# A change to a kernel

A Trainium2 kernel in raw Bass. Each change is traced through the code before it is run; then its result is given, and at the end why.

## The inputs

From the reference program:

~~~python
D_MODEL = 1024
BATCH = 1
SEQ = 512
DEPTH = 2
N_MIXERS = 2
D_FF = 2816
EPS = 1e-6
A_HEADS = 4
A_DK = 128
A_DV = 256
A_QK = A_HEADS * A_DK
A_V = A_HEADS * A_DV
A_CONV = 4
A_CHUNK = 64
A_PROJ = 2 * A_QK + 2 * A_V + 2 * A_HEADS
B_HEADS = 4
B_DH = 128
B_DV = 2 * B_DH
B_QK = B_HEADS * 2 * B_DH
B_V = B_HEADS * B_DV
B_PROJ = 2 * B_QK + B_V
ROPE_THETA = 500000.0
ROPE_DIM = B_DH // 4
Q_BLOCK = 128
N_A = (DEPTH + 1) // 2
N_B = DEPTH // 2
kernel_name = "hybrid_mlstm_diffattn_macaron_adaln"
_drawn_inputs = setup_inputs
def setup_inputs(seed: int = 0) -> dict:
    key = jax.random.key(seed)
    ks = jax.random.split(key, 24)
    f32 = jnp.float32
    def nrm(k, shape, scale):
        return jax.random.normal(k, shape, f32) * scale
    x = nrm(ks[0], (BATCH, SEQ, D_MODEL), 1.0)
    c = nrm(ks[1], (BATCH, D_MODEL), 1.0)
    offs = jax.random.randint(ks[2], (BATCH, 1), 0, 1024, dtype=jnp.int32)
    positions = (offs + jnp.arange(SEQ, dtype=jnp.int32)[None, :]).astype(jnp.int32)
    ada_w = nrm(ks[3], (DEPTH, D_MODEL, 9 * D_MODEL), 0.3 * D_MODEL ** -0.5)
    ada_base = jnp.zeros((DEPTH, 3, 3, D_MODEL), f32).at[:, :, 2, :].set(1.0)
    ada_b = (ada_base + nrm(ks[4], (DEPTH, 3, 3, D_MODEL), 0.02)).reshape(DEPTH, 9 * D_MODEL)
    norm_g = 1.0 + nrm(ks[5], (DEPTH, 3, D_MODEL), 0.02)
    ffn_w13 = nrm(ks[6], (DEPTH, 2, D_MODEL, 2 * D_FF), D_MODEL ** -0.5)
    ffn_w2 = nrm(ks[7], (DEPTH, 2, D_FF, D_MODEL), D_FF ** -0.5)
    a_w_in = nrm(ks[8], (N_A, D_MODEL, A_PROJ), D_MODEL ** -0.5)
    a_conv_w = nrm(ks[9], (N_A, A_CONV, 2 * A_QK), A_CONV ** -0.5)
    a_conv_b = nrm(ks[10], (N_A, 2 * A_QK), 0.02)
    i_bias = nrm(ks[11], (N_A, A_HEADS), 0.1)
    f_bias = jnp.linspace(3.0, 6.0, A_HEADS, dtype=f32)[None, :] + nrm(ks[12], (N_A, A_HEADS), 0.1)
    a_b_if = jnp.concatenate([i_bias, f_bias], axis=-1)
    a_norm_g = 1.0 + nrm(ks[13], (N_A, A_V), 0.02)
    a_w_out = nrm(ks[14], (N_A, A_V, D_MODEL), A_V ** -0.5)
    b_w_in = nrm(ks[15], (N_B, D_MODEL, B_PROJ), D_MODEL ** -0.5)
    b_lam = nrm(ks[16], (N_B, 4, B_DH), 0.1)
    b_norm_g = 1.0 + nrm(ks[17], (N_B, B_DV), 0.02)
    b_w_out = nrm(ks[18], (N_B, B_V, D_MODEL), B_V ** -0.5)
    final_g = 1.0 + nrm(ks[19], (D_MODEL,), 0.02)
    return {"x": x, "c": c, "positions": positions, "ada_w": ada_w, "ada_b": ada_b,
            "norm_g": norm_g, "ffn_w13": ffn_w13, "ffn_w2": ffn_w2,
            "a_w_in": a_w_in, "a_conv_w": a_conv_w, "a_conv_b": a_conv_b, "a_b_if": a_b_if,
            "a_norm_g": a_norm_g, "a_w_out": a_w_out,
            "b_w_in": b_w_in, "b_lam": b_lam, "b_norm_g": b_norm_g, "b_w_out": b_w_out,
            "final_g": final_g}
def setup_inputs(seed=0):
    import zlib
    import numpy as np
    out = dict(_drawn_inputs(seed))
    spreads = {}
    factors = {'a_conv_b': 8.0, 'a_norm_g': 12.773, 'b_norm_g': 23.937, 'final_g': 7.907}
    for name, (base, spread) in spreads.items():
        noise = np.random.default_rng([zlib.crc32(name.encode()), seed]).standard_normal(out[name].shape)
        drawn = base * np.exp(spread * noise) if base else spread * noise
        out[name] = __import__('jax').numpy.asarray(drawn.astype(out[name].dtype))
    for name, factor in factors.items():
        out[name] = (out[name] * factor).astype(out[name].dtype)
    return out
~~~

## The kernel

This version passes the check below. Parts that the changes do not touch are left out, as marked.

~~~python
import math
from contextlib import ExitStack
import numpy as np
import concourse.bass as bass
from concourse import mybir
F32 = mybir.dt.float32
F32R = mybir.dt.float32r
I32 = mybir.dt.int32
ALU = mybir.AluOpType
ACT = mybir.ActivationFunctionType
AX = mybir.AxisListType
P = 128
D = 1024
S = 512
FF = 2816
KT = D // P
FT = FF // P
ST = S // P
HEADS = 4
# ... lines 20 to 23 left out
LAYERS = 2
SUBS = 3 * LAYERS
# ... lines 26 to 72 left out
O_B_OUT = more_uses(O_B, 2 * HEADS, 2 * HEADS)
O_F3 = more_uses(O_B_OUT, 1, 1)
O_FFN = (O_F0, O_F1, O_F2, O_F3)
N_FFN = (0, 2, 3, 5)
SQUARES = (KT + 1, KT + 4, KT + 1, KT + 1, KT + 4, KT + 1)
SQ_BASE = tuple(sum(SQUARES[:r]) for r in range(SUBS))
ADD_BASE = tuple(SQ_BASE[r] + r for r in range(SUBS))
Q_F0 = 0
Q_A = Q_F0 + KT
# ... lines 82 to 84 left out
Q_B = Q_F2 + 2 * KT
Q_B_OUT = Q_B + 2 * KT
Q_F3 = Q_B_OUT + KT
Q_RESULT = Q_F3 + 2 * KT
Q_IN = (Q_F0, Q_A, Q_F1, Q_F2, Q_B, Q_F3, Q_RESULT)
HALVES = tuple(SQ_BASE[r] - KT * r for r in range(SUBS))
QK_TILE = tuple(8 * (r % 4 // 2) + 2 * (r // 4) + r % 2 for r in range(16))
H2 = S // 2
# ... lines 93 to 99 stand in the diff
COLS = {}
_n = 0
for _name, _w in (("ada_b", SLICES * KT), ("norm_g", SUBS * KT), ("final_g", KT),
# ... lines 103 to 115 left out
def build_trunk(nc, x_rows, c_row, cols, gate_bias, rope_rows, positions, ada, w13, w2, wa, wb, out):
    ctx = ExitStack()
    with ctx:
        def sem(name):
            return ctx.enter_context(nc.semaphore(name))
# ... lines 121 to 129 left out
        h_hi = place("h_hi", [P, KT, S], F32R)
        h_lo = place("h_lo", [P, KT, S], F32R)
# ... lines 132 to 134 left out
        mod = at("mod", [P, KT, S], F32, arena_home + 8192)
        w_hi = [place(f"w_hi{i}", [P, 1024], F32R) for i in range(SLOTS)]
        w_lo = [place(f"w_lo{i}", [P, 1024], F32R) for i in range(SLOTS)]
        buf = [place(f"buf{i}", [P, S]) for i in range(2)]
# ... lines 139 to 146 left out
        region = top[0]
        g_hi = place("g_hi", [P, FT, S], F32R)
        g_lo = place("g_lo", [P, FT, S], F32R)
        region_end = top[0]
        col = place("col", [P, N_COLS])
        ada_v = place("ada_v", [P, SLICES, KT])
# ... lines 153 to 158 left out
        scale_col = place("scale_col", [P, KT])
        gate_col = place("gate_col", [P, KT])
        ones = place("ones", [P, P])
# ... lines 162 to 183 left out
        def carve(parts, start, end):
            made = []
            for name, shape in parts:
                made.append(at(name, shape, F32, start))
                start += int(np.prod(shape[1:])) * 4
            assert start <= end, (parts, start - end)
            return made
        early_ada, x_tok, raw2, raw3 = carve(
            [("early_ada", [P, KT, EARLY, 1024]), ("x_tok", [P, ST, D]), ("raw2", [P, 1024]), ("raw3", [P, 1024])],
            region, region_end)
        early_raw = (raw2, raw3)
        ada_early = carve([("ada_early0", [P, 1024]), ("ada_early1", [P, 1024])], region + 65536, region_end)
        T1, T3, T2, T4 = range(4)
        t_home = ((x_home + 8192, x_home + 12288), (sq_home, sq_home + 4096), (x_home, x_home + 4096),
                  (ada_region, ada_region + 4096))
# ... lines 199 to 207 stand in the diff
        a_wt = carve([("a_wt0", [P, 1280]), ("a_wt1", [P, 1280])], ada_region, region)
        y_home = (ada_region, region + 16384)
        y_hi = [at(f"y_hi{i}", [P, S], F32R, y_home[i]) for i in range(2)]
        y_lo = [at(f"y_lo{i}", [P, S], F32R, y_home[i] + 2048) for i in range(2)]
        b_qk, b_v, b_o, b_at0, b_at1, b_rot, b_tmp = carve(
            [("b_qk", [P, 16, S]), ("b_v", [P, ST, 1024]), ("b_o", [P, 8, S]),
             ("b_at0", [P, ST, S]), ("b_at1", [P, ST, S]),
             ("b_rot", [ROPE_DIM, S]), ("b_tmp", [ROPE_DIM, S])], region, region_end)
        b_at = (b_at0, b_at1)
        b_p0, b_p1 = carve([("b_p0", [P, 2, S]), ("b_p1", [P, 2, S])], ada_region, region)
        b_p = (b_p0, b_p1)
        b_cos, b_sin, trig_a, trig_b = carve(
# ... lines 220 to 224 left out
        stats = ctx.enter_context(nc.psum_tensor("stats", [P, 2, S], F32))
        stat, aux = stats[:, 0, :], stats[:, 1, :]
# ... lines 227 to 242 left out
        src_ready = sem("src_ready")
        act_hi_ready = sem("act_hi_ready")
        act_lo_ready = sem("act_lo_ready")
        g_hi_ready = sem("g_hi_ready")
        g_lo_ready = sem("g_lo_ready")
        full_ready = sem("full_ready")
# ... lines 249 to 297 left out
        neg_m_loaded = sem("neg_m_loaded")
        exp_m_loaded = sem("exp_m_loaded")
        diag_ready = sem("diag_ready")
# ... lines 301 to 306 stand in the diff
        a_sq_ready = sem("a_sq_ready")
        a_pair_ready = sem("a_pair_ready")
        a_ss_done = sem("a_ss_done")
# ... lines 310 to 331 left out
        stored = sem("stored")
# ... lines 333 to 335 left out
        def read_out(eng, T, n):
            eng.wait_ge(acc_free[n % 4], T[n % 4] + n // 4 + 1)
        OPENING, EVEN = (0, 0, 2, 5, 8), (0, 2, 4, 6, 8)
        def tiles_of(tiles, n, cuts):
            return tiles[cuts[n]:cuts[n + 1]]
        def right_sum(t):
# ... lines 342 to 348 stand in the diff
        def ada_place(sl, k):
            if sl in PLAIN_SLICES:
                return (sl - EARLY) * KT + k
# ... lines 352 to 357 left out
        def tok(half):
            return slice(half * H2, (half + 1) * H2)
        def head_bank(h, d):
            return outp[:, d, :] if h == HEADS - 1 else (stat, aux)[d][:, :]
        def mean_bank(half):
            return aux[:, 0:H2] if half == 0 else stat[:, H2:S]
# ... lines 364 to 379 left out
        def _(sp):
            def load_unit(u, src, n=1024, after=None):
                base, more = u
                if 2 <= base < 4:
                    sp.dma_start(early_raw[base - 2][:, :], src).then_inc(early_raw_loaded[base - 2], 16)
                    return
                if base in (4, 5):
                    sp.wait_ge(lo_ready, base - 4 + 1)
                elif after is not None:
                    sp.wait_ge(lo_ready, after)
                elif base > 5:
                    sp.wait_ge(lo_ready, base + more - RAWS + 1)
                sp.dma_start(raw[base % RAWS][:, 0:n], src).then_inc(raw_loaded[base % RAWS], 16)
            def load_ada(sl, k):
                a = ada_place(sl, k)
                if a >= 4:
                    sp.wait_ge(ada_used, a - 3)
                elif a >= 2:
                    sp.wait_ge(x_turned, KT)
                    sp.wait_ge(x_tok_summed, ST)
# ... lines 400 to 406 left out
            def ffn_fast(p):
                B, W, n = U_FAST[p], W_FFN[p], N_FFN[p]
                def store_x(half):
                    sp.wait_ge(src_ready, Q_IN[n] + KT * (half + 1 if p else 1))
                    sp.dma_start(x_copy[:, :, tok(half)], x[:, :, tok(half)]).then_inc(x_stored, 16)
                def load_pair(j):
                    for part, buffer in enumerate(fast_raw(j)):
                        if j == 0:
                            sp.wait_ge(lo_ready, B - (B - 1 - buffer) % RAWS)
                        elif j == 1:
                            sp.wait_ge(t_lo_ready, 4 * (p + 1))
                        else:
                            sp.wait_ge(lo_ready, B + FAST_SLOTS * (j - 2) + 3)
                        sp.dma_start(raw[buffer], w13[p * N13 + 2 * (PLAIN[p] + j) + part])\
                          .then_inc(raw_loaded[buffer], 16)
                if p == 0:
# ... lines 423 to 429 stand in the diff
                            store_x(1)
                    for m in range(2 * PLAIN[p] - 4, 2 * PLAIN[p]):
                        load13(p, m)
# ... lines 433 to 445 left out
                sp.wait_ge(unit_done, W)
                sp.dma_start(x[:, :, :], x_copy).then_inc(x_loaded, 16)
                if p == 2:
                    sp.wait_ge(product_made, FAST_BEFORE[p] + FAST[p])
                    sp.dma_start(pos_i[:, :], positions.broadcast_to([ROPE_DIM, S])).then_inc(pos_loaded, 16)
# ... lines 451 to 460 left out
            sp.dma_start(col[:, :], cols).then_inc(col_loaded, 16)
# ... lines 462 to 464 left out
            for k in range(KT):
                if k < 4:
                    load13(0, k)
                sp.dma_start(early_ada[:, k, :, :], ada[k:k + KT + 1:KT].rearrange("u p n -> p u n"))\
                  .then_inc(early_loaded[k], 16)
            ffn_fast(0)
            def spread_row(n, row, dst, ready, loaded):
                sp.wait_ge(ready, 1)
                sp.dma_start(row_copy[n], rows[:, row, :]).then_inc(row_stored, 16)
                sp.wait_ge(row_stored, 16 * (n + 1))
                sp.dma_start(dst[:, :, :], row_copy[n].unsqueeze(0).broadcast_to([P, HEADS, S])).then_inc(loaded, 16)
            for u in range(UNITS_A):
                load_unit((U_A + u, 0), wa[u])
                if u == 14:
                    spread_row(0, 4, neg_m, m_rows_ready, neg_m_loaded)
                if u == 18:
                    spread_row(1, 6, exp_m, em_row_ready, exp_m_loaded)
            sp.wait_ge(av_done, HEADS)
            sp.dma_start(cond[:, :], c_row.broadcast_to([P, D])).then_inc(c_loaded, 16)
            ffn_fast(1)
            ffn_fast(2)
            with sp.Fori(0, UNITS_B // 4) as i:
                for k in range(4):
# ... lines 488 to 498 stand in the diff
            pool.memset(mask_st[:, :], 0.0).then_inc(pool_step, 1)
            pool.memset(mask_ts[:, :], 0.0).then_inc(pool_step, 1)
            pool.memset(ones[:, :], 1.0).then_inc(pool_consts, 1)
# ... lines 502 to 522 left out
        def _(pe):
# ... lines 524 to 538 left out
            def first_group(U, T, n):
# ... lines 540 to 545 left out
                for half in range(2):
                    together = 3 if half else 2
                    for k in range(KT):
                        pe.wait_ge(act_lo_ready, Q_IN[n] + 8 * half + k + 1)
# ... lines 550 to 562 left out
            def out_product(U, T, q, s, k, early=()):
                pe.wait_ge(act_lo_ready, q + k + 1)
# ... lines 565 to 599 left out
            def opening_group():
                def product(s, k):
# ... lines 602 to 604 left out
                    pe.wait_ge(act_lo_ready, k + 1)
# ... lines 606 to 625 left out
            def seven_products(p, j, more=0):
                B, F, T = U_FAST[p] + FAST_SLOTS * j, FAST_BEFORE[p], T_FFN[p]
# ... lines 628 to 668 left out
            def ffn(p):
                U, T, W = U_FFN[p], T_FFN[p], W_FFN[p]
# ... lines 671 to 728 left out
            def mixer_a():
                U, T = U_A, T_A
# ... lines 731 to 734 left out
                unit(U + 8, 0, aux[:, :])
                v_half(U + 9, T, 8)
                pe.wait_ge(m_rows_ready, 1)
                for j in range(ST):
                    last = pe.transpose(stat[:, 4 * j:4 * j + 4], rows[:, 2, j * P:(j + 1) * P],
                                        ident[0:HEADS, 0:HEADS])
                last.then_inc(u_turned, 1)
                v_half(U + 13, T, 12)
                def o_tile(t):
# ... lines 744 to 747 left out
                    unit(U + 17 + t, 0, stat[:, :])
                def scores(h):
                    for j in range(ST):
                        take_acc(T, 16 + 4 * h + j)
# ... lines 752 to 767 stand in the diff
                                             start=j == 0, stop=j == ST - 1)
                    last.then_inc(av_done, 1)
                def head_sum(h, bank):
                    pe.wait_ge(a_pair_ready, h + 1)
                    for j in range(ST):
                        last = pe.matmul(bank[:, ST * h + j:ST * h + j + 1],
                                         a_qk[:, h, j * P:(j + 1) * P], ones[:, 0:1], start=True, stop=True)
                    last.then_inc(a_ss_done, 1)
                def spread_inverse(h, bank):
                    pe.wait_ge(a_inv_ready, h + 1)
                    pe.matmul(bank, ones[:, :], neg_m[:, h, :], start=True, stop=True)\
# ... lines 779 to 802 left out
                pe.wait_ge(den_read, 4)
# ... lines 804 to 823 left out
            def mixer_b():
                U, T = U_B, T_B
# ... lines 826 to 916 left out
            pe.matmul(aux[:, 0:2], ones[:, :], lam_mul[:, :], start=True, stop=True).then_inc(lam_sum_done, 1)
# ... lines 918 to 931 left out
            pe.matmul(aux[:, :], ones[:, :], rstd[:, :], start=True, stop=True).then_inc(rstd_spread, 2)
# ... lines 933 to 939 left out
        def _(act):
# ... lines 941 to 950 left out
            def split_high(q, k, t=slice(0, S), bias=None, dst=None):
                act.wait_ge(src_ready, q + 1)
                if bias is None:
                    ins = act.activation(h_hi[:, k, t] if dst is None else dst, buf[k % 2][:, t], ACT.Copy)
                else:
                    ins = act.activation(h_hi[:, k, t], modulated_home(q, k)[:, t], ACT.Identity,
                                         bias=bias[:, k:k + 1])
                ins.then_inc(act_hi_ready, 1)
# ... lines 959 to 962 left out
            def norm(n, U, last_square, mixer=False):
# ... lines 964 to 977 left out
                for k in range(KT):
                    split_high(Q_IN[n] + KT + k, k, tok(1), ada_v[:, 3 * n, :])
# ... lines 980 to 982 left out
            def gate_of(p, f):
# ... lines 984 to 987 left out
                act.activation(buf[j][:, :], acc[:, 2 * j, :], ACT.Silu).then_inc(acc_free[2 * j], 1)
            def product_high(p, f):
                j = f % 2
                act.wait_ge(acc_free[2 * j + 1], T_FFN[p][2 * j + 1] + f // 2 + 1)
                act.activation(g_hi[:, f, :], buf[j][:, :], ACT.Copy).then_inc(g_hi_ready, 1)
            def fast_pairs(p):
                B, W, F, c = U_FAST[p], W_FFN[p], FAST_BEFORE[p], PLAIN[p] - 4
                def full_modulated(ks):
                    for k in ks:
                        act.wait_ge(act_lo_ready, Q_IN[N_FFN[p]] + KT + k + 1)
                        act.activation(mod[:, k, :], mod[:, k, :], ACT.Identity,
                                       bias=ada_v[:, 3 * N_FFN[p], k:k + 1]).then_inc(full_ready, 1)
                def right_high(i):
                    t = (T1, T3, T2, T4)[i]
                    act.wait_ge(t_summed, 4 * p + i + 1)
                    if t in (T1, T2):
# ... lines 1004 to 1023 left out
                def fast_gate(j):
                    act.wait_ge(unit_done, B + FAST_SLOTS * (j + 1))
                    act.wait_ge(g_lo_ready, FT * p + PLAIN[p] + j - 1)
                    act.activation(buf[j % 2][:, :].rearrange("p (a s) -> p a s", a=2), gate_halves(j), ACT.Silu)\
                       .then_inc(gate_made, 1)
                def fast_high(j):
                    act.wait_ge(product_made, F + j + 1)
                    act.activation(g_hi[:, PLAIN[p] + j, :], buf[j % 2][:, :], ACT.Copy).then_inc(g_hi_ready, 1)
                U = U_FFN[p] + 2 * c
                high_part(U + 4)
                gate_of(p, c)
                high_part(U + 5)
                product_high(p, c)
                if p:
                    full_modulated(range(KT // 2))
                gate_of(p, c + 1)
                high_part(U + 6)
                product_high(p, c + 1)
                if p:
                    full_modulated(range(KT // 2, KT))
                high_part(U + 7)
                for i in range(4):
                    right_high(i)
                gate_of(p, c + 2)
                for n in range(2):
                    factor_high(0, n)
# ... lines 1050 to 1115 left out
            def mixer_a():
                U, T = U_A, T_A
                for t in range(8):
                    high_part(U + t + 4)
                    read_out(act, T, t)
                    act.activation(a_qk[:, t, :], buf[t % 2][:, :], ACT.Silu).then_inc(a_qk_ready, 1)
# ... lines 1122 to 1127 left out
                act.activation(rows[:, 6, :], rows[:, 5, :], ACT.Ln, bias=1.0).then_inc(f_log_ready, 1)
                def o_gate(t):
                    act.wait_ge(unit_done, U + 17 + t + 1)
                    act.activation(a_o[:, t, :], stat[:, :], ACT.Tanh, scale=0.5).then_inc(a_o_ready, 1)
                def decays(h):
                    act.wait_ge(diag_ready, h + 1)
                    if h >= 2:
                        act.wait_ge(av_done, h - 1)
                    for j in range(ST):
                        u = u_col[:, 4 * j + h:4 * j + h + 1]
                        o = WT_OFF[j]
                        ins = act.activation(a_wt[h % 2][:, o:o + P], buf[h % 2][:, j * P:(j + 1) * P],
                                             ACT.Exp, bias=u)
                        if j < ST - 1:
                            ins = act.activation(a_wt[h % 2][:, o + P:o + S - j * P],
                                                 neg_m[:, h, (j + 1) * P:S], ACT.Exp, bias=u)
                    ins.then_inc(decay_ready, 1)
# ... lines 1145 to 1154 left out
                def keep_factor(h, bank):
                    act.wait_ge(a_inv_spread, h + 1)
                    act.activation(exp_m[:, h, :], bank, ACT.Copy).then_inc(a_factor_ready, 1)
# ... lines 1158 to 1186 left out
                act.wait_ge(av_done, 4)
# ... lines 1188 to 1209 left out
            def mixer_b():
                U, T = U_B, T_B
# ... lines 1212 to 1234 left out
                def exps(n):
# ... lines 1236 to 1240 left out
                    for c in range(2):
                        act.activation(b_p[n % 2][:, c, 0:(i + 1) * P], acc[:, 2 + c, 0:(i + 1) * P], ACT.Exp,
                                       bias=neg_max[:, n % 2, c:c + 1], accum_out=row_sum[:, n % 2, c:c + 1])\
# ... lines 1244 to 1261 left out
                def keep_factor(h):
                    act.wait_ge(b_inv_spread, h + 1)
                    act.activation(b_qk[:, 9 + 2 * h, :], aux[:, :], ACT.Copy).then_inc(b_factor_ready, 1)
# ... lines 1265 to 1318 left out
            def scale_column(k):
                act.wait_ge(scale_summed, k + 1)
                act.activation(scale_col[:, k:k + 1], early_sum[:, 1, k:k + 1], ACT.Identity,
                               scale=col[:, COLS["norm_g"] + k:COLS["norm_g"] + k + 1],
                               bias=gate_col[:, k:k + 1]).then_inc(scale_made, 1)
            def shift_column(k):
                if k in POOL_SHIFTS:
                    n = POOL_SHIFTS.index(k) + 1
# ... lines 1327 to 1330 left out
                else:
                    act.wait_ge(shift_summed, k + 1 - sum(n < k for n in POOL_SHIFTS))
                act.activation(ada_v[:, 0, k:k + 1], early_sum[:, 0, k:k + 1], ACT.Identity,
                               bias=col[:, COLS["ada_b"] + k:COLS["ada_b"] + k + 1]).then_inc(shift_made, 1)
            def first_split(k):
                act.wait_ge(src_ready, k + 1)
                act.wait_ge(shift_made, k + 1)
                act.activation(h_hi[:, k, :], stat[:, :], ACT.Identity, bias=ada_v[:, 0, k:k + 1])\
                   .then_inc(act_hi_ready, 1)
                act.activation(mod[:, k, :], stat[:, :], ACT.Identity, bias=ada_v[:, 0, k:k + 1])\
                   .then_inc(full_ready, 1)
            high_part(0)
            keep_x(4)
            keep_x(5)
            act.wait_ge(col_loaded, 16)
            act.wait_ge(early_bias, 1)
            scale_column(0)
# ... lines 1348 to 1368 left out
        def _(dve):
            chain = [0]
            def link(ins):
                chain[0] += 1
                ins.then_inc(dve_step, 1)
                dve.wait_ge(dve_step, chain[0])
# ... lines 1375 to 1381 left out
            def lows(q, bias, make, t=slice(0, S)):
                def low(k):
                    dve.wait_ge(act_hi_ready, q + k + 1)
                    hi = h_hi[:, k, t].bitcast(F32)
                    if bias is None:
                        ins = dve.tensor_tensor(h_lo[:, k, t], buf[k % 2][:, t], hi, ALU.subtract)
                    else:
                        ins = dve.scalar_tensor_tensor(out=h_lo[:, k, t], in0=modulated_home(q, k)[:, t],
                                                       scalar=bias[:, k:k + 1], in1=hi,
                                                       op0=ALU.add, op1=ALU.subtract)
# ... lines 1392 to 1399 stand in the diff
            def inverse_rms(n, half):
                dve.wait_ge(std_ready, 2 * n + half + 1)
                dve.reciprocal(rstd[:, tok(half)], rstd[:, tok(half)]).then_inc(rstd_ready, 1)
            def norm(n, U, update=None, add=None, mixer=False):
                dve.wait_ge(ada_ready, 3 * n + 2 - EARLY)
                dve.scalar_tensor_tensor(out=scale_col[:, :], in0=ada_v[:, 3 * n + 1, :], scalar=1.0,
                                         in1=colv("norm_g", n * KT, KT), op0=ALU.add, op1=ALU.mult)\
                   .then_inc(scale_ready, 1)
                def between(k):
# ... lines 1409 to 1412 left out
                    if k == 4:
                        add(4)
                        update(5)
                    if k == 5:
                        add(5)
# ... lines 1418 to 1423 left out
                def modulated(k, half):
# ... lines 1425 to 1430 left out
                    dve.scalar_tensor_tensor(out=modulated_home(Q_IN[n], k)[:, tok(half)], in0=x[:, k, tok(half)],
                                             scalar=scale_col[:, k:k + 1], in1=rstd[:, tok(half)],
                                             op0=ALU.mult, op1=ALU.mult).then_inc(src_ready, 1)
# ... lines 1434 to 1463 left out
            def add_square(r, i, t, more=0):
                dve.wait_ge(sq_done, SQ_BASE[r] + i + 1 + more)
                dve.wait_ge(sq_added, ADD_BASE[r] + i + 1 + more)
                dve.tensor_tensor(sumsq[:, t], sumsq[:, t], sq[:, t], ALU.add).then_inc(sq_added, 1)
            def ada_tile(src, by, total, done):
                dve.tensor_tensor_reduce(out=src, in0=src, in1=by, scale=1.0, scalar=0.0,
                                         op0=ALU.mult, op1=ALU.add, accum_out=total).then_inc(done, 1)
# ... lines 1471 to 1504 left out
            def fast_pairs(p):
                B, W, F, c = U_FAST[p], W_FFN[p], FAST_BEFORE[p], PLAIN[p] - 4
                U = U_FFN[p] + 2 * c
                def right_sum_of(i):
# ... lines 1509 to 1511 left out
                    dve.wait_ge(full_ready, KT * p + (KT if i else KT // 2))
# ... lines 1513 to 1515 left out
                def right_low(i):
# ... lines 1517 to 1519 left out
                    if t == T2:
                        ins = dve.scalar_tensor_tensor(out=t_lo[t][:, :, :], in0=right_sum(t), scalar=-1.0, in1=hi,
                                                       op0=ALU.mult, op1=ALU.subtract)
                    else:
                        ins = dve.tensor_tensor(t_lo[t][:, :, :], right_sum(t), hi, ALU.subtract)
                    ins.then_inc(t_lo_ready, 1)
# ... lines 1526 to 1690 left out
            def mixer_a():
                U, T = U_A, T_A
                for t in range(8):
# ... lines 1694 to 1699 left out
                    for back in range(1, TAPS):
                        ins = dve.scalar_tensor_tensor(out=y[:, back:S], in0=p[:, 0:S - back],
# ... lines 1702 to 1705 left out
                    ins.then_inc(acc_free[t % 4], 1)
# ... lines 1707 to 1711 left out
                dve.tensor_scalar(R[0], aux[0:HEADS, :], gbias[:, 0:1], None, ALU.add).then_inc(dve_step, 1)
# ... lines 1713 to 1726 left out
                link(dve.tensor_tensor_scan(R[3], R[2], R[2], 0.0, ALU.max, ALU.max))
                link(dve.tensor_scalar(R[4], R[3], -1.0, None, ALU.mult))
                dve.tensor_tensor(R[5], R[1], R[3], ALU.add).then_inc(m_rows_ready, 1)
                v_evac(U + 9, a_v, 0, 0)
                dve.wait_ge(u_turned, 1)
                dve.tensor_copy(u_col[:, :], stat[:, 0:ST * HEADS]).then_inc(u_col_ready, 1)
                def diagonal(h):
# ... lines 1734 to 1736 left out
                    dve.tensor_tensor(buf[h % 2][:, :].rearrange("p (j k) -> p j k", k=P),
                                      neg_m[:, h, :].rearrange("p (j k) -> p j k", k=P),
                                      mask_st[:, :].unsqueeze(1).broadcast_to([P, ST, P]), ALU.add)\
                       .then_inc(diag_ready, 1)
                def weights(h):
                    dve.wait_ge(decay_ready, h + 1)
                    for j in range(ST):
                        dve.wait_ge(st_done, 4 * h + j + 1)
                        w = a_wt[h % 2][:, WT_OFF[j]:WT_OFF[j] + S - j * P]
# ... lines 1746 to 1753 stand in the diff
                    chain[0] += 1
                    dve.wait_ge(dve_step, chain[0])
# ... lines 1756 to 1761 stand in the diff
                def gated(t):
                    dve.wait_ge(a_o_ready, t + 1)
                    dve.scalar_tensor_tensor(out=a_o[:, t, :], in0=a_o[:, t, :], scalar=1.0,
                                             in1=a_h[:, t, :], op0=ALU.add, op1=ALU.mult)\
                       .then_inc(gated_ready, 1)
                def pair(h):
                    dve.wait_ge(a_sq_ready, h + 1)
                    dve.tensor_tensor(a_qk[:, h, :], a_qk[:, h, :], a_qk[:, 4 + h, :], ALU.add)\
                       .then_inc(a_pair_ready, 1)
                def inverse(h):
                    cs = slice(ST * h, ST * h + ST)
                    dve.wait_ge(a_std_ready, h + 1)
                    link(dve.reciprocal(head_inv[:, cs], head_std[:, cs]))
                    dve.tensor_tensor(neg_m[:, h, :].rearrange("p (j k) -> p j k", k=P),
# ... lines 1776 to 1778 left out
                link(dve.tensor_scalar(ag_col[:, :], colv("a_norm_g", 0, 8), 0.5, None, ALU.mult))
                diagonal(0)
                diagonal(1)
                v_evac(U + 13, a_v, 1, 3)
                weights(0)
# ... lines 1784 to 1794 stand in the diff
                low_part(U + 25)
                gated(0)
# ... lines 1797 to 1804 stand in the diff
                gated(3)
                pair(2)
                low_part(U + 27)
                def make(t):
                    h = t // 2
                    if t >= 2:
                        dve.wait_ge(act_lo_ready, Q_A_OUT + t - 1)
                    dve.wait_ge(a_factor_ready, h + 1)
                    dve.wait_ge(gated_ready, t + 1)
                    dve.scalar_tensor_tensor(out=buf[t % 2][:, :], in0=a_o[:, t, :],
                                             scalar=ag_col[:, t:t + 1], in1=exp_m[:, h, :],
                                             op0=ALU.mult, op1=ALU.mult).then_inc(src_ready, 1)
                def low(t):
                    lo, hi = (y_lo[t][:, :], y_hi[t][:, :]) if t < 2 else (h_lo[:, t, :], h_hi[:, t, :])
# ... lines 1819 to 1830 stand in the diff
                make(3)
                inverse(2)
                low(2)
                pair(3)
                low(3)
# ... lines 1836 to 1839 left out
                low(4)
                inverse(3)
                low(5)
                make(6)
                make(7)
                low(6)
                low(7)
# ... lines 1847 to 1859 left out
            def trig_arguments():
# ... lines 1861 to 1865 left out
                dve.tensor_scalar(C, B, math.pi / 2, None, ALU.add).then_inc(trig_arg, 1)
            def mixer_b():
                U, T = U_B, T_B
# ... lines 1869 to 1876 left out
                def rope(t):
# ... lines 1878 to 1883 left out
                    dve.tensor_tensor(q, b_tmp[:, :], b_rot[:, :], ALU.add).then_inc(rope_done, 1)
# ... lines 1885 to 1893 left out
                def combine(n):
# ... lines 1895 to 1902 left out
                    dve.scalar_tensor_tensor(out=pr[:, 0, 0:N], in0=pr[:, 0, 0:N], scalar=inv[:, 0:1],
                                             in1=pr[:, 1, 0:N], op0=ALU.mult, op1=ALU.add).then_inc(p_ready, 1)
# ... lines 1905 to 1922 left out
                def make(t):
                    h = t // 2
                    if t >= 2:
                        dve.wait_ge(act_lo_ready, Q_B_OUT + t - 1)
                    dve.wait_ge(b_factor_ready, h + 1)
                    dve.scalar_tensor_tensor(out=buf[t % 2][:, :], in0=b_o[:, t, :],
                                             scalar=bg_col[:, t % 2:t % 2 + 1], in1=b_qk[:, 9 + 2 * h, :],
                                             op0=ALU.mult, op1=ALU.mult).then_inc(src_ready, 1)
                def low(t):
                    dve.wait_ge(act_hi_ready, Q_B_OUT + t + 1)
                    dve.tensor_tensor(h_lo[:, t, :], buf[t % 2][:, :], h_hi[:, t, :].bitcast(F32), ALU.subtract)\
                       .then_inc(act_lo_ready, 1)
# ... lines 1935 to 1990 left out
            dve.scalar_tensor_tensor(out=gate_col[:, :], in0=colv("ada_b", KT, KT), scalar=1.0,
                                     in1=colv("norm_g", 0, KT), op0=ALU.add, op1=ALU.mult).then_inc(early_bias, 1)
            dve.wait_ge(lam_sum_done, 1)
            dve.tensor_copy(lam_exp[:, :], aux[:, 0:2]).then_inc(lam_sum_kept, 1)
# ... lines 1995 to 1999 left out
            link(dve.reciprocal(inv_col[:, :], std_col[:, :]))
# ... lines 2001 to 2006 left out
            def first_tiles(k):
                dve.wait_ge(early_loaded[k], 16)
                ada_tile(early_ada[:, k, 1, :], cond_bank, early_sum[:, 1, k:k + 1], scale_summed)
                if k not in POOL_SHIFTS:
                    ada_tile(early_ada[:, k, 0, :], cond_bank, early_sum[:, 0, k:k + 1], shift_summed)
            def first_modulated(k):
                dve.wait_ge(scale_made, k + 1)
                if k == 0:
                    dve.wait_ge(rstd_spread, 2)
                if k >= 4:
# ... lines 2017 to 2026 stand in the diff
            first_tiles(0)
            for k in range(KT):
                first_modulated(k)
                if k + 1 < KT:
# ... lines 2031 to 2039 left out
            update, add = ffn(3)
            for half in range(2):
                if half:
                    update()
                    add()
                inverse_rms(SUBS, half)
                dve.wait_ge(rstd_ready, 2 * SUBS + half + 1)
                for k in range(KT):
                    dve.scalar_tensor_tensor(out=x[:, k, tok(half)], in0=x[:, k, tok(half)],
                                             scalar=colv("final_g", k), in1=rstd[:, tok(half)],
                                             op0=ALU.mult, op1=ALU.mult).then_inc(src_ready, 1)
# ... lines 2051 to 2097 left out
~~~

## The check

Each version is built for the chip and then run in the instruction-level simulator with its race detector on. The run must end, and the outputs must be finite and agree with the reference within bounds. A version can fail by a data race, a semaphore race, a deadlock, NaN or inf, wrong values, a read of memory that it has not written, or a refusal by the build. The simulator fills memory that was never written with NaN and refuses most reads of bytes that still belong to an earlier tile.

## Change 1, to the kernel above

~~~diff
--- before.py
+++ after.py
@@ -93,7 +93,7 @@
 LATE_MIXER = (2, 3, 5, 6)
 SLICES = 9 * LAYERS
 EARLY = 2
-POOL_SHIFTS = (4, 5, 6)
+POOL_SHIFTS = (4, 5, 6, 7)
 PLAIN_SLICES = (2, 3)
 LATE_SLICES = ((4, 9), (9, 14), (14, 18))
 MOST = 5
@@ -199,9 +199,11 @@
         t_hi = [at(f"t_hi{i}", [P, KT // 2, H2], F32R, t_home[i][0]) for i in range(4)]
         t_lo = [at(f"t_lo{i}", [P, KT // 2, H2], F32R, t_home[i][1]) for i in range(4)]
         x_copy = nc.dram_tensor("x_copy", (P, KT, S), F32, kind="Internal").ap()
-        a_qk, a_v, a_o, a_h, neg_m, exp_m = carve(
+        a_qk, a_v, a_o, a_h, neg_m, exp_m, a_ws0, a_ws1 = carve(
             [("a_qk", [P, 8, S]), ("a_v", [P, ST, 1024]), ("a_o", [P, 8, S]), ("a_h", [P, 8, S]),
-             ("neg_m", [P, HEADS, S]), ("exp_m", [P, HEADS, S])], region, region_end)
+             ("neg_m", [P, HEADS, S]), ("exp_m", [P, HEADS, S]), ("a_ws0", [P, S - P]), ("a_ws1", [P, S - P])],
+            region, region_end)
+        a_ws = (a_ws0, a_ws1)
         rows = at("rows", [HEADS, 8, S], F32, region + 3 * 16384)
         row_copy = nc.dram_tensor("row_copy", (2, HEADS, S), F32, kind="Internal").ap()
         WT_OFF = (0, 512, 896, 1152)
@@ -301,6 +303,8 @@
         decay_ready = sem("decay_ready")
         st_done = sem("st_done")
         av_done = sem("av_done")
+        weights_summed = sem("weights_summed")
+        den_done = sem("den_done")
         den_read = sem("den_read")
         a_o_ready = sem("a_o_ready")
         gated_ready = sem("gated_ready")
@@ -342,7 +346,9 @@
             rows, half = ((0, 0), (0, 1), (1, 1), (1, 0))[t]
             return mod[:, rows * KT // 2:(rows + 1) * KT // 2, tok(half)]
         def modulated_home(q, k):
-            return mod[:, k, :] if any(Q_IN[n] <= q < Q_IN[n] + 2 * KT for n in N_FFN[1:]) else buf[k % 2]
+            return mod[:, k % homes(q), :]
+        def homes(q):
+            return KT if any(Q_IN[n] <= q < Q_IN[n] + 2 * KT for n in N_FFN[1:]) else 4
         def late_tiles(p, o, m):
             tiles = [(sl, k) for k in range(KT) for sl in range(*LATE_SLICES[p])][6 * o:6 * o + 6]
             return tiles[2 * m:2 * m + 2]
@@ -423,7 +429,7 @@
                     for i, sl in enumerate(PLAIN_SLICES):
                         for m in range(4):
                             load13(p, 4 * i + 4 + m)
-                            for k in (range(0, 0), range(0, 2), range(2, 5), range(5, 8))[m] if i == 0 else (2 * m, 2 * m + 1):
+                            for k in (range(0, 0), range(0, 4), range(4, 6), range(6, 8))[m] if i == 0 else (2 * m, 2 * m + 1):
                                 load_ada(sl, k)
                         if i == 0:
                             store_x(0)
@@ -488,11 +494,11 @@
                     load_unit((U_B + k, 4 * i), wb[4 * i + k])
             ffn_fast(3)
             for half in range(2):
-                for k in (0, 4):
-                    sp.wait_ge(src_ready, Q_IN[SUBS] + 8 * half + k + 4)
-                    sp.dma_start(out[k:k + 4, :, tok(half)].rearrange("k p s -> p k s"),
-                                 x[:, k:k + 4, tok(half)]).then_inc(stored, 16)
-            sp.wait_ge(stored, 16 * 4)
+                for k, n in ((0, 4), (4, 2), (6, 2)):
+                    sp.wait_ge(src_ready, Q_IN[SUBS] + 8 * half + k + n)
+                    sp.dma_start(out[k:k + n, :, tok(half)].rearrange("k p s -> p k s"),
+                                 x[:, k:k + n, tok(half)]).then_inc(stored, 16)
+            sp.wait_ge(stored, 16 * 6)
         @block.gpsimd
         def _(pool):
             pool.memset(ident[:, :], 0.0).then_inc(pool_step, 1)
@@ -752,16 +758,19 @@
                         pe.matmul(acc[:, j, 0:S - j * P], a_qk[:, 4 + h, j * P:(j + 1) * P],
                                   a_qk[:, h, j * P:S], start=True, stop=True).then_inc(st_done, 1)
                 def mix(h, between=()):
+                    if h:
+                        pe.wait_ge(den_read, h)
+                    pe.wait_ge(weights_summed, h + 1)
+                    pe.matmul(aux[:, 0:P], ones[:, :], a_wt[h % 2][:, 0:P], start=True, stop=True)
+                    pe.matmul(aux[:, P:S], ones[:, :], a_ws[h % 2][:, :], start=True, stop=True)\
+                      .then_inc(den_done, 1)
                     pe.wait_ge(out_free[0], O_A[0] + h + 1)
                     pe.wait_ge(out_free[1], O_A[1] + h + 1)
-                    if h:
-                        pe.wait_ge(den_read, h)
                     for j in range(ST):
                         if j in between:
                             between[j]()
                         read_out(pe, T, 16 + 4 * h + j)
                         w = a_wt[h % 2][:, WT_OFF[j]:WT_OFF[j] + S - j * P]
-                        pe.matmul(aux[:, j * P:S], ones[:, :], w, start=j == 0, stop=j == ST - 1)
                         for d in range(2):
                             c0 = h * DV + d * P
                             last = pe.matmul(outp[:, d, j * P:S], a_v[:, j, c0:c0 + P], w,
@@ -1392,8 +1401,8 @@
                     ins.then_inc(act_lo_ready, 1)
                 for k in range(KT + 1):
                     if k < KT:
-                        if k >= 2:
-                            dve.wait_ge(act_lo_ready, q + k - 1)
+                        if k >= homes(q):
+                            dve.wait_ge(act_lo_ready, q + k - homes(q) + 1)
                         make(k)
                     if k >= 1:
                         low(k - 1)
@@ -1746,8 +1755,19 @@
                         dve.scalar_tensor_tensor(out=w, in0=acc[:, j, 0:S - j * P], scalar=DK ** -0.5, in1=w,
                                                  op0=ALU.mult, op1=ALU.mult)\
                            .then_inc(acc_free[j], 1)
-                def heads_out(h):
-                    dve.wait_ge(av_done, h + 1)
+                    for j in range(1, ST):
+                        if j == 1:
+                            read_out(dve, T, 16 + 4 * h)
+                        read_out(dve, T, 16 + 4 * h + j)
+                        n = (j - 1) * P
+                        w = a_wt[h % 2][:, P:S] if j == 1 else a_ws[h % 2][:, n:]
+                        ins = dve.tensor_tensor(a_ws[h % 2][:, n:], w,
+                                                a_wt[h % 2][:, WT_OFF[j]:WT_OFF[j] + S - j * P], ALU.add)
+                        if j < ST - 1:
+                            link(ins)
+                    ins.then_inc(weights_summed, 1)
+                def divisor(h):
+                    dve.wait_ge(den_done, h + 1)
                     dve.wait_ge(exp_m_loaded, 16)
                     dve.scalar_tensor_tensor(out=rstd[:, :], in0=aux[:, :], scalar=-1.0, in1=exp_m[:, h, :],
                                              op0=ALU.mult, op1=ALU.max).then_inc(dve_step, 1)
@@ -1756,6 +1776,8 @@
                     dve.tensor_tensor(rstd[:, :], aux[:, :], rstd[:, :], ALU.max).then_inc(den_read, 1)
                     dve.wait_ge(den_read, h + 1)
                     link(dve.reciprocal(sq[:, :], rstd[:, :]))
+                def heads_out(h):
+                    dve.wait_ge(av_done, h + 1)
                     for d in range(2):
                         dve.tensor_tensor(a_h[:, 2 * h + d, :], outp[:, d, :], sq[:, :], ALU.mult)\
                            .then_inc(out_free[d], 1)
@@ -1784,11 +1806,13 @@
                 low_part(U + 21)
                 weights(1)
                 diagonal(2)
+                divisor(0)
+                heads_out(0)
                 low_part(U + 22)
                 diagonal(3)
-                heads_out(0)
                 weights(2)
                 low_part(U + 23)
+                divisor(1)
                 heads_out(1)
                 low_part(U + 24)
                 weights(3)
@@ -1797,8 +1821,9 @@
                 gated(1)
                 pair(0)
                 pair(1)
+                divisor(2)
+                heads_out(2)
                 low_part(U + 26)
-                heads_out(2)
                 inverse(0)
                 inverse(1)
                 gated(2)
@@ -1819,12 +1844,13 @@
                     dve.wait_ge(act_hi_ready, Q_A_OUT + t + 1)
                     dve.tensor_tensor(lo, buf[t % 2][:, :], hi.bitcast(F32), ALU.subtract)\
                        .then_inc(act_lo_ready, 1)
+                divisor(3)
                 make(0)
+                heads_out(3)
                 make(1)
+                low(0)
                 gated(4)
-                low(0)
                 gated(5)
-                heads_out(3)
                 low(1)
                 low_part(U + 28)
                 make(2)
@@ -2017,10 +2043,11 @@
                     dve.wait_ge(x_kept_act, k - 3)
                 if k:
                     dve.wait_ge(act_lo_ready, k)
+                    dve.wait_ge(full_ready, k)
                 dve.scalar_tensor_tensor(out=stat[:, :], in0=x[:, k, :], scalar=scale_col[:, k:k + 1],
                                          in1=aux[:, :], op0=ALU.mult, op1=ALU.mult).then_inc(src_ready, 1)
             def first_low(k):
-                dve.wait_ge(full_ready, k + 1)
+                dve.wait_ge(act_hi_ready, k + 1)
                 dve.scalar_tensor_tensor(out=h_lo[:, k, :], in0=stat[:, :], scalar=ada_v[:, 0, k:k + 1],
                                          in1=h_hi[:, k, :].bitcast(F32), op0=ALU.add, op1=ALU.subtract)\
                    .then_inc(act_lo_ready, 1)
~~~

### Trace

1. Inventory, in diff order.
- `POOL_SHIFTS` gains 7.
- `a_ws0`, `a_ws1` of [P, 384] are carved after `exp_m`.
- Semaphores `weights_summed` and `den_done` are added.
- `modulated_home` returns `mod[:, k % homes(q), :]`, with 8 or 4 homes.
- The early `load_ada` groups become 0-3, 4-5 and 6-7.
- Output stores go from 2 to 3 per half.
- `mix` makes the `aux` denominator with two matmuls, from `a_wt` and `a_ws`.
- The self-wait in `lows` follows `homes(q)`.
- `weights` adds the tiles into `a_ws`; `divisor` is split from `heads_out`, and their calls move.
- `first_modulated` gains a `full_ready` wait, and `first_low` waits on `act_hi_ready` in place of `full_ready`. Both concern the PSUM bank `stat`.

2. `POOL_SHIFTS`. DVE skips shift tile 7 by `if k not in POOL_SHIFTS`. ACT's `shift_column(7)` takes n = index + 1 = 4. No DVE shift tile follows k = 7, so no later `shift_summed` threshold moves. The Pool loop is left out; the printed consumers agree with the tuple.

3. Space. The old carve is 4·16384 + 2·8192 = 81920 bytes. Two tiles of 1536 give 84992. The region is 2·22·512·4 = 90112, so it fits. The bytes from 81920 on were `g_lo` tiles 18 and 19 and `raw2`. DVE writes them in mixer A, after the first FFN; `exp_m` just below likewise lies over `g_lo`. `rows` ends far below. In mixer B `b_rot` starts at 81920, after the `den_done` wait of `divisor(3)` has closed the last PE read of `a_ws`.

4. `a_ws` contents. j = 1 writes columns 0:384 from `a_wt[:, 128:512]` plus `a_wt[:, 512:896]`. j = 2 adds `a_wt[:, 896:1152]` to columns 128:384. j = 3 adds `a_wt[:, 1152:1280]` to 256:384. These are the output columns P:S, 2P:S and 3P:S of the former accumulation. The in-place chain is linked after j = 1 and j = 2. Each `read_out(dve, ...)` waits for that j's own multiply, for example acc_free[0] at T[0] + 4 + h + 1. Reads of fresh weights are therefore closed.

5. Reuse at h = 2. Does ACT overwrite `a_wt[0]` while DVE still sums head 0? `decays(2)` waits `av_done` 1. PE reaches that only after `weights_summed` 1, the final DVE sum, and its matmuls complete in order. `weights(2)` rewrites `a_ws[0]` after `divisor(0)` has waited `den_done` 1. Heads 1 and 3 pair the same way on slot 1. No overlap remains.

6. The denominator bank. The two `start=True` matmuls cover 0:128 and 128:512 of `aux`. The second clears the bank's written bits but not the data, and neither half accumulates later, so the values stay. For h > 0 PE waits `den_read` h, incremented by DVE's last read of `aux`. For h = 0 the previous use ended before `m_rows_ready`. `divisor` then reads after `den_done`, and the F32 SBUF operands are legal for PE.

7. Does the new schedule in mixer A deadlock? `divisor(0)` needs `den_done` 1, which needs `weights_summed` 1 from the earlier `weights(0)`. `divisor(3)` needs `weights_summed` 4 and `den_read` 3; both increments precede it on DVE. `heads_out(3)` now precedes `make(1)` and `low(0)`, so it would hang if a `between` callback of mix(3) needed those. The `mix` call sites are left out and no printed line shows such a dependency. `sq` stays live across `make(0)`, which writes only `buf[0]`. `low(1)` still follows the av_done 4 wait, so `y_lo[1]`, placed over `a_v`, remains protected.

8. `mod` in the mixers. Homes 0 to 3 occupy `arena_home + 8192` to `arena_home + 16384`. ACT and DVE both use `modulated_home`, so producer and consumers agree. In `lows` make(4) waits for act_lo_ready q + 1, meaning low(0) is complete, and low(0) itself waited for the high half. For a `bias is None` call, low(0) waited for ACT's read of `buf[0]`, but make(2) no longer waits for low(0); no printed line makes such a call. What else lies in the arena is not printed, so that place stays open without a shown conflict.

9. Loads and stores. The final stores wait for src_ready offsets 4, 6 and 8, then 12, 14 and 16, with final count 6·16 = 96; the row groups cover 0:8. The early ada group now asks for k = 5 before load13(7), with an `ada_used` wait of 2 for a = 5. The consumer order is left out, so no cycle can be shown.

10. The opening pipeline, k = 0. DVE writes `stat` and increments `src_ready` to 1. ACT's `first_split(0)` reads `stat` into `h_hi` and raises `act_hi_ready` to 1, then reads `stat` again into `mod` and raises `full_ready` to 1. Before the change `first_low(0)` waited `full_ready` 1, after both ACT reads. Now `dve.wait_ge(act_hi_ready, k + 1)` opens after the first. DVE's `in0=stat[:, :]` then has no order against ACT's second read.

11. Does another line order them? In `first_modulated(k)` the new `full_ready` k wait comes after `first_low(k - 1)`, so it protects only the next write of `stat`. That WAR is closed, but the two reads are not. `shift_made` is raised before the split. For k = 4, `act_hi_ready` 5 likewise precedes `full_ready` 5. At k = 7 the same holds.

12. Is a read against a read harmless? `stat` is `stats[:, 0, :]`, 512 fp32, exactly one 2 KiB bank, and both instructions span all partitions. The Trainium skill's PSUM page says a ScalarE read and a VectorE read of one bank and quadrant at the same time raise `PSUM_COLLISION` and return wrong data; synchronization must be by bank and quadrant. ACT issues its second read right behind the first, while DVE's wait opens at the first's completion, so overlap is possible, eight times.

13. Weighing. The `a_ws` arithmetic and reuse close. The arena contents, the mix callbacks and the ada ordering are open only through left-out lines. The one conflict carried by printed lines is the unordered pair of reads of bank `stat` by ACT and DVE. It comes at the start of the kernel, ahead of every mixer question. The forecast is a PSUM bank conflict, with doubt about whether the check reports a pair of reads.

Verdict before the run: it fails with a data race (chance of passing: 45 in 100).

### Result

The version failed with a data race.

~~~text
PsumBankConflict: PSUM bank conflict (core 0): DVE READ(stats) and the earlier Activation READ(stats) both use PSUM bank 6, partitions 0-31, and nothing orders them: the earlier instruction is Activation instruction #20 and engine DVE is only synchronized with Activation instructions through #19.
Prior Instruction I-8656 : ACT Activation out=[dt.float32@mod_53_set:[[4096, 128], [1, 512]]] in=[dt.float32@stats_set:[[1024, 128], [1, 512]], dt.float32@ada_v_74_set:[[144, 128], [1, 1]], 1, 0] func=ActivationFunctionType.Identity  update:S[full_ready]++1
Current Instruction I-12095 : DVE TensorScalarPtr wait:S[act_hi_ready]>=1 out=[dt.float32r@h_lo_51_set:[[4096, 128], [1, 512]]] in=[dt.float32@stats_set:[[1024, 128], [1, 512]], dt.float32@ada_v_74_set:[[144, 128], [1, 1]], dt.float32@h_hi_50_set:[[4096, 128], [1, 512]]] op0=AluOpType.add reverse0=False op1=AluOpType.subtract reverse1=False apply_transpose=False is_tensor_scalar_addr=False is_scalar_tensor_tensor=True is_tensor_tensor_scan=False negate_second_output=False  update:S[act_lo_ready]++1
~~~

## Trying a fix

Step 10 found this fault. ACT instruction #20, the `first_split` activation with output `mod` that updates `full_ready`, and DVE's `first_low`, waiting only `act_hi_ready` >= 1, both read `stats`, PSUM bank 6. DVE knows Activation only through #19. A repair must put `first_low` behind `full_ready` k + 1 again.

~~~diff
--- before.py
+++ after.py
@@ -2044,9 +2044,8 @@
                 if k:
                     dve.wait_ge(act_lo_ready, k)
-                    dve.wait_ge(full_ready, k)
                 dve.scalar_tensor_tensor(out=stat[:, :], in0=x[:, k, :], scalar=scale_col[:, k:k + 1],
                                          in1=aux[:, :], op0=ALU.mult, op1=ALU.mult).then_inc(src_ready, 1)
             def first_low(k):
-                dve.wait_ge(act_hi_ready, k + 1)
+                dve.wait_ge(full_ready, k + 1)
                 dve.scalar_tensor_tensor(out=h_lo[:, k, :], in0=stat[:, :], scalar=ada_v[:, 0, k:k + 1],
                                          in1=h_hi[:, k, :].bitcast(F32), op0=ALU.add, op1=ALU.subtract)\
~~~

`full_ready` k + 1 follows both ACT reads of `stat` in queue order, so `first_low(k)` reads the bank alone, and the later write in `first_modulated` waits for `act_lo_ready` behind it. The wait on `full_ready` k there becomes redundant and goes. The wait adds no cycle, since `first_split(k)` does not need `first_low(k)`. The remaining risk is a second fault that the first hid: the reordered ada loads, the four homes in `mod`, or the order in `mix`. Chance of passing: 77 in 100.

The patched version passed the check.

The run confirms that the patched version passes the check, with the rest of change 1 kept; it was not run on a chip. The patch cures the fault and gives up the overlap of `first_low` with ACT's second read of `stat`. "A repair must put `first_low` behind `full_ready`" is too strong: ACT's second read could instead wait for `act_lo_ready` `k + 1`, with the added `full_ready` wait kept. That it adds no deadlock rests partly on the left-out lines of the opening loops, and it was not run.

## Why change 1 failed

The deciding rule comes from the message and agrees with the Trainium skill's PSUM page: ScalarE and VectorE must not read one bank and quadrant at once. Before the change, `first_low` waited for `full_ready` `k + 1`, raised after ACT's second read. The `full_ready` `k` wait that change 1 added guarded only the next write of `stat`. A chip would be harmed if the reads overlap, which is likely; not run.

The trace in hindsight. The forecast was right, by the right cause. Steps 10 to 12 decided it, and they hold. The result settles the doubt in step 13: the check does report a pair of reads. Steps 2, 6, 7, 8 and 9 rested partly on left-out lines, namely the Pool loop, earlier `aux` uses, the `mix` callbacks, the arena contents and the ada order; the patched version keeps those edits and passed, so none of them fails this check. Step 12's "eight times" is reasoning, since the run reported the first pair only.

To carry over. When a consumer's wait is moved to an earlier semaphore, list every access the producer still makes to that PSUM bank after the increment. A ScalarE read against a VectorE read of the same bank and quadrant needs an order too.
